# A change to a kernel

A Trainium2 kernel in Tile. Each change is traced through the code before it is run; then its result is given, and at the end why.

## The inputs

From the reference program:

~~~python
D_MODEL = 1024
BATCH = 1
SEQ = 512
DEPTH = 2
CHUNK = 64
MEM_LEN = 256
N_MIXERS = 2
N_A = (DEPTH + 1) // 2
N_B = DEPTH // 2
D_LRU = D_MODEL // 2
LRU_BLOCKS = 8
LRU_BLK = D_LRU // LRU_BLOCKS
CONV_WIDTH = 4
LRU_C = 8.0
FOX_HEADS = 8
FOX_HD = 64
FOX_WIDTH = FOX_HEADS * FOX_HD
Q_BLOCK = 128
XA_HEADS = 4
XA_HD = 128
XA_WIDTH = XA_HEADS * XA_HD
D_FF = 4 * D_MODEL
EPS = 1e-6
NEG_INF = -1e30
D_RWKV = D_MODEL // 2
HEAD_SIZE = 64
N_HEADS = D_RWKV // HEAD_SIZE
D_DECAY_LORA = max(32, int(round(1.8 * D_MODEL ** 0.5 / 32)) * 32)
D_AAA_LORA = max(32, int(round(1.8 * D_MODEL ** 0.5 / 32)) * 32)
D_MV_LORA = max(32, int(round(0.7 * D_MODEL ** 0.5 / 32)) * 32)
D_GATE_LORA = max(32, int(round(0.6 * D_MODEL ** 0.8 / 32)) * 32)
D_POOL = D_MODEL // 2
POOL_WINDOWS = (2, 4, 8, 16)
N_POOL_GROUPS = len(POOL_WINDOWS)
POOL_GROUP = D_POOL // N_POOL_GROUPS
D_FF_2 = ((8 * D_MODEL // 3 + 255) // 256) * 256
N_IN = N_SHIFT + D_POOL + 2 * D_MODEL
def setup_inputs(seed=0):
    out = dict(first_inputs(seed))
    for name, value in second_inputs(seed + 1).items():
        if name != "x":
            out[name + "_2"] = value
    return out
def setup_inputs(seed=0):
    import zlib
    import numpy as np
    out = dict(_drawn_inputs(seed))
    spreads = {}
    factors = {'norm_mem': 8.0,
     'xa_q_gain': 8.0,
     'xa_k_gain': 8.0,
     'b_rgate': 8.0,
     'b_igate': 8.0,
     'fox_q_gain': 8.0,
     'fox_k_gain': 8.0,
     'norm1_g_2': 3.423,
     'v_down_2': 5.148,
     'mu_v_2': 8.0,
     'w_up_2': 8.0,
     'a0_2': 8.0,
     'a_up_2': 3.713,
     'v0_2': 41.435,
     'v_up_2': 5.525,
     'k_k_2': 35.336,
     'k_a_2': 5.481,
     'r_k_2': 2.855,
     'lnx_g_2': 7.761,
     'lnx_b_2': 64.0,
     'pool_scale_2': 5.754,
     'norm2_g_2': 7.276}
    for name, (base, spread) in spreads.items():
        noise = np.random.default_rng([zlib.crc32(name.encode()), seed]).standard_normal(out[name].shape)
        drawn = base * np.exp(spread * noise) if base else spread * noise
        out[name] = __import__('jax').numpy.asarray(drawn.astype(out[name].dtype))
    for name, factor in factors.items():
        out[name] = (out[name] * factor).astype(out[name].dtype)
    return out
~~~

## The kernel

This version passes the check below. Parts that the changes do not touch are left out, as marked.

~~~python
import math
from contextlib import ExitStack, contextmanager
import concourse.bass as bass
import concourse.tile as tile
from concourse import mybir
from concourse._compat import with_exitstack
F32 = mybir.dt.float32
F32R = mybir.dt.float32r
BF16 = mybir.dt.bfloat16
I32 = mybir.dt.int32
I8 = mybir.dt.int8
AF = mybir.ActivationFunctionType
ALU = mybir.AluOpType
AX = mybir.AxisListType
PSUM = bass.MemoryType.PSUM
DRAM = bass.MemoryType.DRAM
P = 128
S = 512
D = 1024
KT = D // P
NTT = S // P
MEM = 256
FF = 4096
FF2 = 2816
EPS = 1e-6
EPS_GN = 64e-5
NEG = -1e30
# ... lines 28 to 43 left out
PARAMS, NPARAM = _param_layout()
CONSTS = dict(ident=(0, 128), tri=(128, 128), bones=(256, 128), rowm=(384, 2), invpos=(386, 16), m32=(402, 4))
CONSTS_B = dict(maskS=(0, 384), rst=(384, 512), identb=(896, 128), negb=(1024, 128))
class Net:
    def __init__(self, ctx, tc, aps):
# ... lines 49 to 51 left out
        self.const = ctx.enter_context(tc.tile_pool(name="const", bufs=1))
        self.keep = ctx.enter_context(tc.tile_pool(name="keep", bufs=1))
        self.kept = {"x": 8, "h": 16, "a": 16}
        self.kept.update(wst=3, w=4)
        self.pools, self.bufs = {}, {}
        self.params = self.const.tile([P, NPARAM], F32, tag="params", name="params")
        nc.sync.dma_start(out=self.params, in_=aps["params"])
        self.consts = self.const.tile([P, 406], F32, tag="consts", name="consts")
        for n, (o, w) in CONSTS.items():
            setattr(self, n, self.consts[:, o : o + w])
        self.smtag, self.ns = "sm", "ns"
        self.tail = self.mrs = None
        self.wpool = self.sqpool = False
        self.ones = self.const.tile([P, P], F32, tag="ones", name="ones")
        nc.vector.memset(self.ones, 1.0)
        self.ones_b = self.const.tile([P, 32], BF16, tag="ones_b", name="ones_b")
        nc.vector.memset(self.ones_b, 1.0)
    def nm(self, s):
        self.n += 1
        return f"{s}{self.n}"
    @contextmanager
    def stage(self, name, sbuf, psum):
        tc = self.tc
        with tc.tile_pool(name=name, bufs=1, reuse_waits="tile") as sp, \
             tc.tile_pool(name=name + "s", bufs=5, reuse_waits="tile") as self.sp, \
             tc.tile_pool(name=name + "p", bufs=1, space=PSUM, reuse_waits="tile") as pp:
            self.pools = {**{t: sp for t in sbuf}, **{t: pp for t in psum}}
            self.bufs = {**sbuf, **psum}
            self.wn = 0
            yield
    def t(self, tag, dt=F32, cols=512):
        while isinstance(self.bufs.get(tag), str):
            tag = self.bufs[tag]
        if tag in self.kept:
            return self.keep.tile([P, cols], dt, tag=tag, name=self.nm(tag), bufs=self.kept[tag])
        return self.pools[tag].tile([P, cols], dt, tag=tag, name=self.nm(tag), bufs=self.bufs[tag])
    def tr(self, tag):
        return self.t(tag, F32R)
    @contextmanager
    def smalls(self, tag):
        old, self.smtag = self.smtag, tag
        yield
        self.smtag = old
    def small(self, cols, name="sm", dt=F32, tag=None, bufs=None):
        tag = tag or self.smtag
        bufs = 4 if bufs is None and tag in ("hs", "ns") else bufs
        t = self.sp.tile([P, max(cols, 32)], dt, tag=tag, name=self.nm(name), bufs=bufs)
        return t[:, :cols]
    def par(self, name, k=None):
        o, w = PARAMS[name]
        if k is None:
            return self.params[:, o : o + w]
        return self.params[:, o + k : o + k + 1]
    def split_into(self, hi, lo, src, pool=False):
        self.nc.scalar.copy(hi, src)
        return (self.nc.gpsimd if pool else self.nc.vector).tensor_tensor(out=lo, in0=src, in1=hi.bitcast(F32), op=ALU.subtract)
    def split(self, src, tag):
        hi, lo = self.tr(tag), self.tr(tag)
        self.split_into(hi, lo, src)
        return hi, lo
    def gain_split(self, src, gain, hi, lo):
        nc = self.nc
        nc.scalar.activation(hi, src, AF.Copy, scale=gain)
        nc.vector.scalar_tensor_tensor(out=lo, in0=src, scalar=gain, in1=hi.bitcast(F32), op0=ALU.mult,
                                       op1=ALU.subtract)
    def wload(self, src, tag=None):
        n = src.shape[1]
        st = self.t("wst", F32, 1024)
        tags = ("w", "w", "wx", "wx") if "wx" in self.bufs else ("w",)
        if tag is None:
            tag = tags[self.wn % len(tags)]
            self.wn += 1
            hi, lo = self.t(tag, F32R, 1024), self.t(tag, F32R, 1024)
        else:
            hi, lo = self.tr(tag), self.tr(tag)
        self.nc.sync.dma_start(out=st[:, :n], in_=src)
        self.split_into(hi[:, :n], lo[:, :n], st[:, :n], self.wpool)
        return hi, lo
    def mm3(self, out, lhi, llo, rhi, rlo, start, stop):
        nc = self.nc
        nc.tensor.matmul(out, lhsT=lhi, rhs=rhi, start=start, stop=False)
        nc.tensor.matmul(out, lhsT=lhi, rhs=rlo, start=False, stop=False)
        self.last_mm = nc.tensor.matmul(out, lhsT=llo, rhs=rhi, start=False, stop=stop)
    def dense(self, blocks, rhs, evac):
        nk = len(rhs)
        for i, b in enumerate(blocks):
            whi, wlo = self.wload(b)
            ps = self.t("mm")
            for k in range(nk):
                c = slice(k * P, (k + 1) * P)
                self.mm3(ps, whi[:, c], wlo[:, c], rhs[k][0], rhs[k][1], k == 0, k == nk - 1)
            evac(i, ps)
    def dense_tok(self, blocks, lhs, ntt, evac):
        ws = [self.wload(b) for b in blocks]
        nk = 2 * len(blocks)
        for tt in range(ntt):
            t = slice(tt * P, (tt + 1) * P)
            ps = self.t("mm")
            for k in range(nk):
                whi, wlo = ws[k // 2]
                c = slice(k % 2 * 512, k % 2 * 512 + 512)
                self.mm3(ps, lhs[k][0][:, t], lhs[k][1][:, t], whi[:, c], wlo[:, c], k == 0, k == nk - 1)
            evac(tt, ps)
    def rsqrt(self, src, n, scale=1.0, eps=0.0, floor=None):
        nc = self.nc
        m = self.small(n, "rm")
        if floor is None:
# ... lines 159 to 170 left out
        return y
    def mean_sq(self, acc, n, np_):
        ss = np_[:, 0:n]
        for tt in range(n):
            self.nc.tensor.matmul(ss[:, tt : tt + 1], lhsT=acc[:, tt * P : (tt + 1) * P], rhs=self.ones[:, 0:1],
                                  start=True, stop=True)
        return self.rsqrt(ss, n, 1.0 / D, EPS)
    def bcast(self, rs, n, out):
        for tt in range(n):
            self.nc.tensor.matmul(out[:, tt * P : (tt + 1) * P], lhsT=rs[:, tt : tt + 1].to_broadcast([P, P]),
                                  rhs=self.ident, start=True, stop=True)
    def add_sq(self, acc, x, first):
        nc = self.nc
        sq = acc if first else self.t("sq")[:, : x.shape[1]]
        nc.scalar.activation(sq, x, AF.Square)
        if not first:
            (nc.gpsimd if self.sqpool else nc.vector).tensor_tensor(out=acc, in0=acc, in1=sq, op=ALU.add)
    def boundary(self, gain, shift=None, tag="h", out=None):
        nc = self.nc
        tail, self.tail = self.tail, None
        h = None if out else [(self.tr(tag), self.tr(tag)) for _ in range(KT)]
        held = {}
        for half in range(2):
            cols = slice(half * 256, half * 256 + 256)
            order = list(range(KT))
            nw = tail["spare"] if tail else 0
            if half and tail:
                nres = (4 if "wx" in self.bufs else 2) + nw
                order = order[KT - nres :] + order[: KT - nres]
            for n, j in enumerate(order):
                if tail:
                    if half and n < nres:
                        whi, wlo = held[j]
                    else:
                        whi, wlo = held[j] = self.wload(tail["blocks"][j], "a" if j < nw else None)
                    ps = self.t("mm")[:, :256]
                    nk = len(tail["rhs"])
                    for k, (rhi, rlo) in enumerate(tail["rhs"]):
                        c = slice(k * P, (k + 1) * P)
                        self.mm3(ps, whi[:, c], wlo[:, c], rhi[:, cols], rlo[:, cols], k == 0, k == nk - 1)
                    self.add_x(j, ps, tail["gain"], cols)
                if n == 0:
                    acc = self.t("acc")[:, :256]
                self.add_sq(acc, self.x[j][:, cols], n == 0)
            np_ = self.t("np")
            with self.smalls(self.ns):
                rs = self.mean_sq(acc, 2, np_)
            bc = np_[:, 256:]
            self.bcast(rs, 2, bc)
            for k, x in enumerate(self.x):
                t = self.t("hn")[:, :256]
                nc.vector.scalar_tensor_tensor(out=t, in0=x[:, cols], scalar=gain[:, k : k + 1], in1=bc, op0=ALU.mult,
                                               op1=ALU.mult)
                if out:
                    out(k, cols, t)
                    continue
                hi, lo = h[k][0][:, cols], h[k][1][:, cols]
                if shift is None:
                    self.last = self.split_into(hi, lo, t)
                else:
                    sh = shift[:, k : k + 1]
                    nc.scalar.activation(hi, t, AF.Identity, bias=sh)
                    self.last = nc.vector.scalar_tensor_tensor(out=lo, in0=t, scalar=sh, in1=hi.bitcast(F32), op0=ALU.add,
                                                   op1=ALU.subtract)
        return h
    def dense_first(self, blocks, rhs, evac, tags, ws=None):
        nk = len(rhs)
        ws = [self.wload(b) for b in blocks] if ws is None else ws
        pss = [self.t(tags[i]) for i in range(len(blocks))]
        for half in range(2):
            cols = slice(half * 256, half * 256 + 256)
            for w, ps in zip(ws, pss):
                for k in range(nk):
                    c = slice(k * P, (k + 1) * P)
                    whi, wlo = w
                    if isinstance(w, list):
                        (whi, wlo), c = w[k // 4], slice(k % 4 * P, k % 4 * P + P)
                    self.mm3(ps[:, cols], whi[:, c], wlo[:, c], rhs[k][0][:, cols], rhs[k][1][:, cols], k == 0,
                             k == nk - 1)
        for i, ps in enumerate(pss):
            evac(i, ps)
    def add_x(self, j, ps, gain=None, cols=slice(0, S)):
        nc = self.nc
        x = self.x[j][:, cols]
        if gain is None:
            nc.vector.tensor_tensor(out=x, in0=ps, in1=x, op=ALU.add)
        else:
            nc.vector.scalar_tensor_tensor(out=x, in0=ps, scalar=gain[:, j : j + 1], in1=x, op0=ALU.mult, op1=ALU.add)
    def mlp1(self, l):
        nc = self.nc
        self.sqpool = True
        with self.stage(f"m{l}", dict(WMLP, acc=2, sq=2, hn=3, t=2, ast=3, ada=2, adp=6), dict(np=1, mm=7)):
            h = self.boundary(self.par(f"norm_mlp{l}"))
            for g in range(4):
                act = []
                def evac(i, ps):
                    t = self.t("t")
                    nc.scalar.activation(t, ps, AF.Relu)
                    hi, lo = self.tr("a"), self.tr("a")
                    nc.scalar.activation(hi, t, AF.Square)
                    nc.vector.tensor_tensor(out=t, in0=t, in1=t, op=ALU.mult)
                    nc.vector.tensor_tensor(out=lo, in0=t, in1=hi.bitcast(F32), op=ALU.subtract)
                    act.append((hi, lo))
                w = self.a["w_mlp_in"][l, g * 8 : g * 8 + 8]
                if g == 0:
                    self.dense_first([w[i] for i in range(4)], h, evac, ["mm"] * 4)
                for i in range(4 if g == 0 else 0, 8):
                    self.dense([w[i]], h, evac)
                    if i in (2, 6) and g:
                        self.ada_piece(l, 3 * g + i // 4)
                    if i in (4, 6) and not g:
                        with self.tc.issue_after(self.last.ins):
                            self.ada_piece(l, i // 4 - 1 if i == 4 else 1)
                if g == 3:
                    self.ada_piece(l, 11)
                    self.tail = dict(blocks=[self.a["w_mlp_out"][l, g, j] for j in range(8)], rhs=act, gain=None, spare=0)
                    break
                for j in range(8):
                    self.dense([self.a["w_mlp_out"][l, g, j]], act, lambda _, ps: self.add_x(j, ps))
                    if j == 2:
                        self.ada_piece(l, 3 * g + 2)
    def head_norm(self, src, H, hd, tag, scale=None):
        nc = self.nc
        raw = self.t("raw")
        if scale is None:
            nc.scalar.copy(raw, src)
        else:
            nc.scalar.activation(raw, src, AF.Copy, scale=scale)
        sq = self.t("hsq")
        nc.scalar.activation(sq, raw, AF.Square)
        with self.smalls("hs"):
            ss = self.small(H, "hss")
            nc.vector.tensor_reduce(out=ss, in_=sq.rearrange("p (h d) -> p h d", h=H), axis=AX.X, op=ALU.add)
            rs = self.rsqrt(ss, H, 1.0 / hd, EPS)
        t = self.t(tag)
        nc.vector.tensor_tensor(out=t.rearrange("p (h d) -> p h d", h=H), in0=raw.rearrange("p (h d) -> p h d", h=H),
                                in1=rs.unsqueeze(2).to_broadcast([P, H, hd]), op=ALU.mult)
        return t
    def transpose_cols(self, toks, c, tag="tp"):
        ps = self.t(tag)
        for tt, t in enumerate(toks):
            self.nc.tensor.transpose(ps[:, tt * P : (tt + 1) * P], t[:, c * P : (c + 1) * P], self.ident)
        return ps
    def mem_load(self, l):
        nc = self.nc
        g = self.par(f"norm_mem{l}")
        h, acc = [], None
        for k in range(0, KT, 2):
            t = self.t("mem")
            nc.sync.dma_start(out=t.rearrange("p (a m) -> p a m", a=2),
                              in_=self.a["memT"][k * P : (k + 2) * P, :].rearrange("(a p) m -> p a m", p=P))
            hi, lo = self.tr("mh"), self.tr("mh")
            for j in range(2):
                c = slice(j * MEM, (j + 1) * MEM)
                self.gain_split(t[:, c], g[:, k + j : k + j + 1], hi[:, c], lo[:, c])
                h.append((hi[:, c], lo[:, c]))
            if self.mrs is None:
                acc = acc if k else self.t("macc")
                self.add_sq(acc, t, k == 0)
        if self.mrs is None:
            np_ = self.t("np")
            nc.vector.tensor_tensor(out=acc[:, :MEM], in0=acc[:, :MEM], in1=acc[:, MEM:], op=ALU.add)
            self.mrs = self.const.tile([P, 2], F32, tag="mrs", name="mrs")
            with self.smalls(self.ns):
                nc.vector.tensor_copy(self.mrs, self.mean_sq(acc, 2, np_))
        return h
    def mem_kv(self, l, h):
        nc = self.nc
        kn, vt = [], []
        for n in range(2):
            pss = [self.t("mm") for _ in range(2)]
            for kb in range(4):
                whi, wlo = self.wload(self.a["w_mem_kv"][l, n, kb])
                for j in range(2):
                    k, c = 2 * kb + j, slice(j * 512, j * 512 + 512)
                    for tt in range(2):
                        t = slice(tt * P, (tt + 1) * P)
                        self.mm3(pss[tt], h[k][0][:, t], h[k][1][:, t], whi[:, c], wlo[:, c], k == 0, k == KT - 1)
            for tt in range(2):
                rs = self.mrs[:, tt : tt + 1]
                if n == 0:
                    kn.append(self.head_norm(pss[tt], 4, P, "mtn", rs))
                else:
                    v = self.t("vm")
                    nc.scalar.activation(v, pss[tt], AF.Copy, scale=rs)
                    vt.append(v)
        khi, klo = [self.tr("kv") for _ in range(2)], [self.tr("kv") for _ in range(2)]
        for hd in range(4):
            ps = self.transpose_cols(kn, hd)
            c = slice((hd % 2) * MEM, (hd % 2 + 1) * MEM)
            self.gain_split(ps[:, :MEM], self.par(f"xa_k{l}"), khi[hd // 2][:, c], klo[hd // 2][:, c])
        return khi, klo, vt
    def cross(self, l, qn, kv):
        nc = self.nc
        khi, klo, vt = kv
        g = self.small(1, "xg")
        nc.vector.tensor_scalar(out=g, in0=self.par(f"xa_q{l}"), scalar1=1.0 / math.sqrt(P), scalar2=None, op0=ALU.mult)
        q = []
        for hd in range(4):
            ps = self.transpose_cols(qn, hd)
            hi, lo = self.tr("qk"), self.tr("qk")
            self.gain_split(ps, g, hi, lo)
            q.append((hi, lo))
        os = []
        for tt in range(NTT):
            t = slice(tt * P, (tt + 1) * P)
            sums = self.small(4, "sums")
            pts = []
            for hp in range(2):
                sc = self.t("sc")
                for j in range(2):
                    hd = 2 * hp + j
                    c = slice(j * MEM, (j + 1) * MEM)
                    self.mm3(sc[:, c], q[hd][0][:, t], q[hd][1][:, t], khi[hp][:, c], klo[hp][:, c], True, True)
                nm = self.small(2, "nm")
                nc.vector.tensor_reduce(out=nm, in_=sc.rearrange("p (h m) -> p h m", h=2), axis=AX.X, op=ALU.max,
                                        negate=True)
                pr = self.t("pr")
                for j in range(2):
                    c = slice(j * MEM, (j + 1) * MEM)
                    nc.scalar.activation(pr[:, c], sc[:, c], AF.Exp, bias=nm[:, j : j + 1],
                                         accum_out=sums[:, 2 * hp + j : 2 * hp + j + 1])
                pt = self.t("pt")
                for b in range(4):
                    c = slice(b * P, (b + 1) * P)
                    nc.tensor.transpose(pt[:, c], pr[:, c], self.ident)
                prt = self.t("prt")
                nc.vector.tensor_copy(prt, pt)
                pts.append(prt)
            po = self.t("po")
            for hd in range(4):
                c = slice(hd * P, (hd + 1) * P)
                for mt in range(2):
                    b = 2 * (hd % 2) + mt
                    nc.tensor.matmul(po[:, c], lhsT=pts[hd // 2][:, b * P : (b + 1) * P], rhs=vt[mt][:, c],
                                     start=mt == 0, stop=mt == 1)
            rinv = self.small(4, "rinv")
            nc.vector.reciprocal(rinv, sums)
            o = self.t("os")
            nc.vector.tensor_tensor(out=o.rearrange("p (h d) -> p h d", h=4), in0=po.rearrange("p (h d) -> p h d", h=4),
                                    in1=rinv.unsqueeze(2).to_broadcast([P, 4, P]), op=ALU.mult)
            os.append(o)
        return self.feat(os)
    def feat(self, os):
        o = [(self.tr("a"), self.tr("a")) for _ in range(4)]
        for half in range(2):
            cols = slice(half * 256, half * 256 + 256)
            for i in range(4):
                ps = self.t(("tp", "sc")[i % 2])[:, :256]
                for tt in range(2):
                    self.nc.tensor.transpose(ps[:, tt * P : (tt + 1) * P], os[2 * half + tt][:, i * P : (i + 1) * P],
                                             self.ident)
                self.split_into(o[i][0][:, cols], o[i][1][:, cols], ps)
        return o
    def w_out(self, l, ymix, ymem):
        w = self.a["w_out"]
        self.dense([w[l, j][:, :512] for j in range(8)], ymix, self.add_x)
        self.tail = dict(blocks=[w[l, j][:, 512:] for j in range(8)], rhs=ymem, gain=None, spare=4)
    def softplus_neg(self, src, n):
        nc = self.nc
# ... lines 431 to 449 left out
    def rglru(self, l):
        nc = self.nc
        with self.stage("rg", dict(WTOK, tmp=4, acc=1, macc="raw", sq="tmp", raw=2, hsq="raw", r="tmp", g="tmp", th="tmp",
                                   sb="tmp", tn=4, mem="tn", mtn="tn", mh="qk", qk=8, kv=4, vm="a", wr="a", us=4, z=4,
                                   os="z", sa=4, pr=2, prt=2, bc="acc"),
                        dict(mm=2, tp=2, np="tp", sc=2, pt=1, po=1)):
            self.rglru_body(l)
    def rglru_body(self, l):
# ... lines 458 to 507 left out
        for i in range(4):
# ... lines 509 to 519 left out
            zs.append(z)
        self.wpool = True
        kv = self.mem_kv(l, mh)
        qn = []
# ... lines 524 to 531 left out
        for i in range(4):
# ... lines 533 to 535 left out
            nc.vector.tensor_tensor_scan(out=us[i], data0=zs[i], data1=b, initial=0.0, op0=ALU.mult, op1=ALU.add)
        self.wpool = False
        ymix = []
        def evac_g(i, ps):
            g = self.t("g")
            nc.vector.tensor_tensor(out=g, in0=ps, in1=bc, op=ALU.mult)
            nc.scalar.activation(g, g, AF.Gelu_apprx_tanh)
            nc.vector.tensor_tensor(out=g, in0=g, in1=us[i], op=ALU.mult)
            ymix.append(self.split(g, "a"))
        ymem = self.cross(l, qn, kv)
        self.dense([self.a["w_in_a_g"][i] for i in range(4)], h, evac_g)
        self.w_out(l, ymix, ymem)
    def fox(self, l):
        self.sqpool = False
        with self.stage("fx", dict(WTOK, tmp=3, acc="tmp", sq="tmp", hn="tmp", raw="tmp", hsq="tmp", ct="tmp", tn=4,
                                   mem="tn", mtn="tn", mh="a", macc="tmp", qk=16, kv=4, vm="a", crow=1, clhs=2, pr=2, prt=2, os=4),
                        dict(np="tp", mm=2, tp=1, sc=3, pt=1, po=1)):
            self.fox_body(l)
    def fox_body(self, l):
        nc = self.nc
        h = self.boundary(self.par(f"norm_mix{l}"))
        cb = self.small(256, "cb", BF16, "cb", 1)
        st = self.t("clhs")
        nc.sync.dma_start(out=st[:, :256], in_=self.a["consts_b"][:, 896:1152])
        nc.gpsimd.tensor_copy(cb, st[:, :256])
        identb, negb = cb[:, :P], cb[:, P:]
        tokw = self.a["w_in_b_tok"]
        wf, wfs = self.t("clhs"), self.tr("clhs")
        wfh, wfl = wfs[:, 0:64], wfs[:, 64:128]
        nc.sync.dma_start(out=wf[:, :64], in_=self.a["w_f"])
        self.split_into(wfh, wfl, wf[:, :64])
        gq = self.small(1, "gq", tag="gq", bufs=1)
        nc.vector.tensor_scalar(out=gq, in0=self.par("fox_q"), scalar1=0.125, scalar2=None, op0=ALU.mult)
        qk = []
        def project(n, gain):
            tn = []
            self.dense_tok([tokw[n, kb] for kb in range(4)], h, NTT,
                           lambda tt, ps: tn.append(self.head_norm(ps, 8, 64, "tn")))
            lst = []
            for i in range(4):
                hi, lo = self.tr("qk"), self.tr("qk")
                self.gain_split(self.transpose_cols(tn, i), gain, hi, lo)
                lst.append((hi, lo))
            qk.append(lst)
# ... lines 580 to 602 left out
        clo = self.small(32, "clo")
        nc.vector.tensor_tensor(out=clo, in0=pc[:, :32], in1=chi.bitcast(F32), op=ALU.subtract)
        cvs = [c.rearrange("p (t h) -> p t h", h=8) for c in (chi.bitcast(F32), clo)]
        crow, clhs = None, []
# ... lines 607 to 628 left out
        def evac_v(tt, ps):
            v = self.t("a")
            nc.scalar.copy(v, ps)
            vt.append(v)
        self.dense_tok([tokw[2, kb] for kb in range(4)], h, NTT, evac_v)
        os = []
        for qb in range(NTT):
            t = slice(qb * P, (qb + 1) * P)
# ... lines 637 to 640 left out
            for hd in range(8):
                i, r = hd // 2, slice((hd % 2) * 64, (hd % 2) * 64 + 64)
                r32 = slice(hd % 4 * 32, hd % 4 * 32 + 32)
                sc = self.t("sc")
                self.mm3(sc[:, :nn], q[i][0][r, t], q[i][1][r, t], k[i][0][r, :nn], k[i][1][r, :nn], True, False)
                nc.tensor.matmul(sc[:, :nn], lhsT=clhs[hd // 4][r32, t], rhs=crow[r32, :nn], start=False, stop=False)
                nc.tensor.matmul(sc[:, t], lhsT=identb, rhs=negb, start=False, stop=True)
                nm = self.small(1, "fnm")
                nc.vector.tensor_reduce(out=nm, in_=sc[:, :nk], axis=AX.X, op=ALU.max, negate=True)
                pr = self.t("pr")
                nc.scalar.activation(pr[:, :nk], sc[:, :nk], AF.Exp, bias=nm, accum_out=sums[:, hd : hd + 1])
                pt = self.t("pt")
                for b in range(qb + 1):
                    c = slice(b * P, (b + 1) * P)
                    nc.tensor.transpose(pt[:, c], pr[:, c], self.ident)
                prt = self.t("prt")
                if hd % 2:
                    nc.scalar.copy(prt[:, :nk], pt[:, :nk])
                else:
                    nc.vector.tensor_copy(prt[:, :nk], pt[:, :nk])
                for b in range(qb + 1):
                    nc.tensor.matmul(po[:, hd * 64 : hd * 64 + 64], lhsT=prt[:, b * P : (b + 1) * P],
                                     rhs=vt[b][:, hd * 64 : hd * 64 + 64], start=b == 0, stop=b == qb)
            rinv = self.small(8, "frinv")
            nc.vector.reciprocal(rinv, sums)
            o = self.t("os")
            nc.vector.tensor_tensor(out=o.rearrange("p (h d) -> p h d", h=8),
                                    in0=po.rearrange("p (h d) -> p h d", h=8),
                                    in1=rinv.unsqueeze(2).to_broadcast([P, 8, 64]), op=ALU.mult)
            os.append(o)
        kv = self.mem_kv(l, self.mem_load(l))
        self.dense_tok([tokw[3, kb] for kb in range(4)], h, NTT,
                       lambda tt, ps: xqn.append(self.head_norm(ps, 4, P, "tn")))
        ymix = self.feat(os)
        ymem = self.cross(l, xqn, kv)
        self.w_out(l, ymix, ymem)
    def ada_setup(self):
        nc = self.nc
        self.cact = self.const.tile([P, 8], F32, tag="cact", name="cact")
        nc.scalar.activation(self.cact, self.par("c2"), AF.Silu)
        self.mod = [self.const.tile([P, 48], F32, tag=f"mod{l}", name=f"mod{l}") for l in range(2)]
    def ada_piece(self, l, q):
        nc = self.nc
        acc = self.t("ada")
        for kp in range(4):
            st = self.t("ast", F32, 1024)
            nc.sync.dma_start(out=st, in_=self.a["ada_w"][l, q, kp])
            for j in range(2):
                k = 2 * kp + j
                w = st[:, j * 512 : (j + 1) * 512]
                if k == 0:
                    nc.vector.tensor_scalar(out=acc, in0=w, scalar1=self.cact[:, 0:1], scalar2=None, op0=ALU.mult)
                else:
                    nc.vector.scalar_tensor_tensor(out=acc, in0=w, scalar=self.cact[:, k : k + 1], in1=acc,
                                                   op0=ALU.mult, op1=ALU.add)
        parts = [self.t("adp", BF16) for _ in range(3)]
        for n, p in enumerate(parts):
            nc.scalar.copy(p, acc)
            if n < 2:
                nc.vector.tensor_tensor(out=acc, in0=acc, in1=p, op=ALU.subtract)
        ps = self.t("np")
        for j in range(4):
            for n, p in enumerate(parts):
                nc.tensor.matmul(ps[:, j : j + 1], lhsT=p[:, j * P : (j + 1) * P], rhs=self.ones_b[:, 0:1],
                                 start=n == 0, stop=n == 2)
        c = slice(q * 4, q * 4 + 4)
        nc.vector.tensor_tensor(out=self.mod[l][:, c], in0=ps[:, :4], in1=self.par(f"ada_b{l}")[:, c], op=ALU.add)
    def mod_part(self, l, i):
        return self.mod[l][:, i * 8 : (i + 1) * 8]
    def mod_gain(self, l, i, g):
        t = self.small(8, "mg", tag="mg", bufs=2)
        self.nc.vector.scalar_tensor_tensor(out=t, in0=self.mod_part(l, i), scalar=1.0, in1=self.par(g), op0=ALU.add,
                                            op1=ALU.mult)
        return t
    def mlp2(self, l):
        nc = self.nc
        ht, at = ("a", "h") if l == 0 else ("h", "a")
        with self.stage(f"g{l}", dict(WMLP, acc=2, sq=2, hn=3, t=3), dict(np=1, mm=7)):
            h = self.boundary(self.mod_gain(l, 4, f"norm2_{l}"), self.mod_part(l, 3), ht)
            gt2 = self.mod_part(l, 5)
            gu = self.a["w_gu"]
            for g, (a, b) in enumerate(((0, 8), (8, 16), (16, 22))):
                act, box = [], []
                def evac(j, ps):
                    box.append(ps)
                    if len(box) == 2:
                        t = self.t("t")
                        nc.scalar.activation(t, box[0], AF.Silu)
                        nc.vector.tensor_tensor(out=t, in0=t, in1=box[1], op=ALU.mult)
                        act.append(self.split(t, at))
                        box.clear()
                if g == 0:
                    self.dense_first([gu[l, 0], gu[l, 22], gu[l, 1], gu[l, 23]], h, evac, ["mm"] * 4)
                for i in range(a if g else 2, b):
                    self.dense([gu[l, i], gu[l, 22 + i]], h, evac)
                wd = [self.a[f"w_down{g}"][l, j] for j in range(8)]
                if g == 2:
                    self.tail = dict(blocks=wd, rhs=act, gain=gt2, spare=0)
                else:
                    self.dense(wd, act, lambda j, ps: self.add_x(j, ps, gt2))
    def rwkv_consts(self):
        nc = self.nc
        self.maskS, self.rst = self.t("maskS", I8, 384), self.t("rst", BF16)
        for t, name in ((self.maskS, "maskS"), (self.rst, "rst")):
            o, n = CONSTS_B[name]
            st = self.t("E")
            nc.sync.dma_start(out=st[:, :n], in_=self.a["consts_b"][:, o : o + n])
            nc.gpsimd.tensor_copy(t, st[:, :n])
        self.xbuf = []
        for i in range(3):
            t = self.small(P, "xbuf", tag="xbuf", bufs=3)
            nc.gpsimd.memset(t, 0.0)
            self.xbuf.append(t)
        self.xn = 0
    def rwkv_scb(self):
        self.scbuf, self.d32 = [], []
        for n, tag, cols, lst in ((2, "d32", 256, self.d32), (2, "scb", 1536, self.scbuf)):
            for _ in range(n):
                t = self.t(tag, F32, cols)
                self.nc.gpsimd.memset(t, 0.0)
                lst.append(t.rearrange("p (c t) -> p c t", c=4))
    def shifted(self, ps, l, m, tag):
        nc = self.nc
        o = self.t(tag)
        nc.scalar.activation(o, ps, AF.Copy, scale=self.nmu[:, m : m + 1])
        nc.vector.scalar_tensor_tensor(out=o[:, 1:], in0=ps[:, : S - 1], scalar=self.par(f"mu{l}", m), in1=o[:, 1:],
                                       op0=ALU.mult, op1=ALU.add)
        return o
    def lora_decay(self, l, wa):
        nc = self.nc
        sub = lambda o, a, b: nc.vector.tensor_tensor(out=o, in0=a, in1=b.bitcast(F32), op=ALU.subtract)
        st = self.t("wst", F32, 1024)
        nc.sync.dma_start(out=st, in_=self.a["wa_up"][l])
        w, a, lo = [self.tr(self.at) for _ in range(3)]
        nc.scalar.copy(w, st[:, :512])
        nc.scalar.copy(a, st[:, 512:])
        h0, h1 = slice(0, 64), slice(64, 128)
        sub(lo[h0], st[h0, :512], w[h0])
        sub(lo[h1], st[h1, 512:], a[h1])
        xs = []
        for s, d in ((h0, h1), (h1, h0)):
# ... lines 782 to 784 left out
            xs.append(x)
        return dict(w=(w, lo, xs[0], h0), a=(a, lo, xs[1], h1))
    def lora_small(self, l, n, src):
        nc = self.nc
        st = self.t("wst", F32, 1024)[0:96, :512]
        nc.sync.dma_start(out=st, in_=self.a["gv_up1"][l, n])
        w, x = self.tr(self.at), self.tr(self.at)
        nc.scalar.copy(w[0:96, :], st)
        nc.vector.tensor_tensor(out=w[64:96, :], in0=st[64:96], in1=w[64:96, :].bitcast(F32), op=ALU.subtract)
        s = src[32 * n : 32 * n + 32, :]
        nc.scalar.copy(x[0:32, :], s)
        nc.scalar.copy(x[64:96, :], s)
        nc.vector.tensor_tensor(out=x[32:64, :], in0=s, in1=x[0:32, :].bitcast(F32), op=ALU.subtract)
        return w, x
    def mm_decay(self, out, op, fc):
        w, lo, x, r = op
        nc = self.nc
        nc.tensor.matmul(out, lhsT=w[:, fc], rhs=x, start=True, stop=False)
        nc.tensor.matmul(out, lhsT=lo[r, fc], rhs=x[r, :], start=False, stop=True)
    def wkv_prep(self, l, i, r, k, v, lora):
# ... lines 805 to 816 left out
        mid = c4(cum)[:, :, 63:64]
        tt(sx[:, :, 1:], c4(cum), mid.to_broadcast([P, 4, P]), ALU.subtract)
        nc.vector.tensor_scalar(out=sx[:, :, 0:1], in0=mid, scalar1=-1.0, scalar2=None, op0=ALU.mult)
        ex, ei = ext("ex"), sx
# ... lines 821 to 829 left out
        if l == 1:
# ... lines 831 to 835 left out
            nc.sync.dma_start(out=d, in_=self.vd[fc, :])
            tt(d, d, v, ALU.subtract)
            tt(d, d, sv, ALU.mult)
            tt(v, v, d, ALU.add)
# ... lines 840 to 843 left out
        sq = self.t("s0")
# ... lines 845 to 876 left out
        for src in (v, ka, be):
# ... lines 878 to 910 left out
    def wkv_prod(self, o):
# ... lines 912 to 914 left out
        for j in range(2):
            r0 = slice(j * 64, j * 64 + 64)
            for c in range(4):
# ... lines 918 to 922 left out
                self.last_cp = nc.vector.copy_predicated(self.scbuf[j][:, c, :], self.maskS, p[:, :384])
    def wkv_levels(self, o, last):
        nc = self.nc
        lq, ec = o["lq"], o["ec"]
# ... lines 927 to 970 left out
    def wkv_diag(self, low):
        nc = self.nc
        B, n = 32, 32
        lb = self.dram.tile([n * B * B], F32, tag="lb", name=self.nm("lb"), bufs=2)
# ... lines 975 to 983 left out
        eng = nc.gpsimd
# ... lines 985 to 990 left out
        xb = self.dram.tile([n * B * B], F32, tag="xb", name=self.nm("xb"), bufs=2)
# ... lines 992 to 1046 left out
    def wkv_out(self, l, i, o, lora):
# ... lines 1048 to 1054 left out
        nc.vector.tensor_scalar(out=sm, in0=sm, scalar1=1.0 / 64, scalar2=None, op0=ALU.mult)
        tt(g8(y), g8(y), sm.unsqueeze(2).to_broadcast([P, 8, 64]), ALU.subtract)
        sq = self.t("yt")
        nc.scalar.activation(sq, y, AF.Square)
        sv = self.small(8, "gv")
        nc.vector.tensor_reduce(out=sv, in_=g8(sq), axis=AX.X, op=ALU.add)
        rs = self.rsqrt(sv, 8, 1.0 / 64, EPS_GN)
        tt(g8(y), g8(y), rs.unsqueeze(2).to_broadcast([P, 8, 64]), ALU.mult)
# ... lines 1063 to 1072 left out
        return self.split(ya, self.at)
    def pool(self, g, ps):
        nc = self.nc
        z, src = self.t("s2"), None
        nc.scalar.copy(z, ps)
        src = z
# ... lines 1079 to 1086 left out
        nc.vector.scalar_tensor_tensor(out=o[:, w:], in0=src[:, w:], scalar=1.0 / w, in1=z[:, w:], op0=ALU.mult,
                                       op1=ALU.subtract)
        nc.vector.tensor_tensor(out=o[:, :w], in0=src[:, :w], in1=self.invpos[:, :w], op=ALU.mult)
        nc.vector.tensor_tensor(out=o[:, :w], in0=o[:, :w], in1=z[:, :w], op=ALU.subtract)
        return o
    def pool_mm(self, l, g, o, poolw):
        py = self.t("pp")
        self.nc.tensor.matmul(py, lhsT=poolw[:, g * P : (g + 1) * P], rhs=o, start=True, stop=True)
        hi, lo = (self.tr(t) for t in (("E", "E"), ("y", "gt"), (self.at,) * 2, (self.at,) * 2)[g])
        self.gain_split(py, self.par(f"pool_s{l}", g), hi, lo)
        return hi, lo
    def rwkv(self, l):
        nc = self.nc
        self.sqpool = False
        with self.stage(f"rw{l}", dict(WRW, acc="s1", sq="s0", hn="s2", maskS=1, rst=1, scb=2, dg=2, d32=2, lp=4, lq=4, ext=2, rkv=4,
                                       s0=2, s1=1, s2=2, s3=1, al=2, rho=2, be=1, ka=1, tok=6, E=2, D=2, z=2,
                                       y=1, yt="s2", gt=1),
                        dict(mm=2, np="pp", pp=2, inv=3, ch=1)):
            self.rwkv_body(l)
    def rwkv_body(self, l):
# ... lines 1107 to 1120 left out
        nc.sync.dma_start(out=poolw, in_=self.a["pool_w"][l])
        sh = []
        evac_s = lambda i, ps: sh.append(self.shifted(ps, l, 12 + i, at))
        blocks = [w[l, 12 + i] for i in range(3)]
        ws = [self.wload(blocks[0]), self.wload(blocks[1])]
        st = self.t("wst", F32, 1024)
        nc.sync.dma_start(out=st, in_=blocks[2])
        parts = [(self.tr("tok"), self.tr("tok")) for _ in range(2)]
        for i, (hi, lo) in enumerate(parts):
            self.split_into(hi, lo, st[:, i * 512 : i * 512 + 512])
        ws.append(parts)
        self.dense_first(blocks, h, evac_s, ["inv"] * 3, ws)
        self.rwkv_scb()
        wa, gl0, gl1 = sh
        nc.scalar.activation(wa[0:64, :], wa[0:64, :], AF.Tanh)
        nc.scalar.activation(gl0, gl0, AF.Sigmoid)
# ... lines 1137 to 1139 left out
        def pooled(g, ps):
            po.append(self.pool(g, ps))
            if g:
                yb.append(self.pool_mm(l, g - 1, po[g - 1], poolw))
        self.dense([w[l, 15 + g] for g in range(2)], h, pooled)
        lora = dict(self.lora_decay(l, wa), gl0=gl0, gup0=gup0, g=self.lora_small(l, 0, gl1))
        if l == 1:
            lora["v"] = self.lora_small(l, 1, gl1)
        self.dense([w[l, 15 + g] for g in range(2, 4)], h, lambda g, ps: pooled(2 + g, ps))
        def rkv_dense(i):
            o = []
            self.dense([w[l, 4 * j + i] for j in range(3)], h,
                       lambda j, ps: o.append(self.shifted(ps, l, 4 * j + i, "rkv")))
            return o
        def evac_b(j, ps):
            t = self.t("x")
            nc.scalar.copy(t, ps)
            mixed.append(t)
# ... lines 1158 to 1161 left out
        def evac_g1(j, ps):
            t = self.t("gt")
            nc.scalar.activation(t, ps, AF.Sigmoid)
            nc.vector.tensor_tensor(out=mixed[j], in0=mixed[j], in1=t, op=ALU.mult)
        gate, out = [], []
        def evac_g0(j, ps):
            t = self.t(("rkv", "rkv", "rkv", "rkv", "be", "ka", "s1", "s3")[j])
            nc.scalar.activation(t, ps, AF.Sigmoid)
            gate.append(t)
        def evac_a(j, ps):
            t = gate[j]
            nc.vector.tensor_tensor(out=t, in0=t, in1=ps, op=ALU.mult)
            nc.vector.tensor_tensor(out=t, in0=t, in1=mixed[j], op=ALU.add)
            out.append(self.split(t, ht))
# ... lines 1176 to 1179 left out
        self.wkv_prod(o)
        g1(0, 2)
        for i in range(4):
            if i < 3:
                nxt = self.wkv_prep(l, i + 1, *rkv, lora)
            with self.tc.issue_after(self.last_mm.ins):
                self.wkv_levels(o, i == 3)
            if i < 3:
                g1(2 * i + 2, 2 * i + 4)
            else:
                g0(4, 6)
            self.wkv_chain(o)
            if i < 3:
                self.wkv_prod(nxt)
            ya.append(self.wkv_out(l, i, o, lora))
            if i < 2:
                rkv = rkv_dense(i + 2)
            if i == 2:
                g0(0, 4)
            o = nxt
        g0(6, 8)
        self.dense([self.a["proj_a"][l, j] for j in range(8)], ya, evac_a)
        self.x = []
        for k in range(KT):
            t = self.t("x")
            nc.sync.dma_start(out=t, in_=self.xd[k * P : (k + 1) * P, :])
            self.x.append(t)
        self.tail = dict(blocks=[self.a["w_out2"][l, j] for j in range(8)], rhs=out, gain=gt1, spare=0)
    def final(self):
        nc = self.nc
        with self.stage("fin", dict(WMLP, acc=2, sq=2, hn=6), dict(np=1, mm=7)):
            self.boundary(self.par("final_g"), out=lambda k, cols, t: nc.sync.dma_start(
                out=self.a["out"][k * P : (k + 1) * P, cols], in_=t))
    def dump(self):
        nc = self.nc
        with self.stage("fin", dict(WMLP, acc=2, sq=2, hn=6), dict(np=1, mm=7)):
            self.boundary(self.par("final_g"), out=lambda k, cols, t: None)
            for k in range(KT):
                nc.sync.dma_start(out=self.a["out"][k * P : (k + 1) * P, :], in_=self.x[k])
    def load_x(self):
        self.nc.sync.dma_start(out=self.consts, in_=self.a["consts"])
        self.x = []
        for k in range(KT):
            t = self.t("x")
            self.nc.sync.dma_start(out=t, in_=self.a["xT"][k * P : (k + 1) * P, :])
            self.x.append(t)
WMLP = dict(wx=4)
WTOK = dict(wx=4)
WRW = dict()
ALL = ("rglru0", "mlp1_0", "fox1", "mlp1_1", "rwkv0", "mlp2_0", "rwkv1", "mlp2_1")
def program(ctx, tc, aps, stages=ALL):
    net = Net(ctx, tc, aps)
    dram = ctx.enter_context(tc.tile_pool(name="dram", bufs=1, space=DRAM))
    net.dram = dram
    net.xd = dram.tile([D, S], F32, tag="xd", name="xd")
    net.vd = dram.tile([512, S], F32, tag="vd", name="vd")
    if stages[0] != "rglru0":
        net.load_x()
    net.ada_setup()
    for l in range(2):
        if (f"rwkv{l}" in stages or f"mlp2_{l}" in stages) and f"mlp1_{l}" not in stages:
            with net.stage(f"ada{l}", dict(ast=4, ada=2, adp=6), dict(np=1)):
                for q in range(12):
                    net.ada_piece(l, q)
    if "rwkv1" in stages and "rwkv0" not in stages:
        net.nc.sync.dma_start(out=net.vd, in_=aps["vfirstT"])
# ... lines 1246 to 1251 left out
def _blocks(w, cols=P):
    import numpy as np
    k, n = w.shape
    return np.ascontiguousarray(
        w.reshape(k // P, P, n // cols, cols).transpose(2, 1, 0, 3).reshape(n // cols, P, (k // P) * cols))
def _tok_blocks(w):
    import numpy as np
    k, n = w.shape
    return np.ascontiguousarray(
        w.reshape(k // 256, 2, P, n // 512, 512).transpose(3, 0, 2, 1, 4).reshape(n // 512, k // 256, P, 1024))
def _blockdiag(w):
    import numpy as np
    o = np.zeros((P, 4, P), w.dtype)
    for b in range(8):
        r = slice((b % 2) * 64, (b % 2 + 1) * 64)
        o[r, b // 2, r] = w[b]
    return o.reshape(P, 512)
def _constants():
# ... lines 1270 to 1272 left out
    for g in range(2):
        for j in range(4):
            for b, v in ((0, 1), (8, 1), (16, -1), (24, -1)):
                rowm[32 * j + 4 * g + j + b, g] = v
    c = dict(ident=p == t, tri=t >= p, bones=p // 64 == t // 64, rowm=rowm,
             invpos=np.broadcast_to(1.0 / np.arange(1, 17), (P, 16)),
             m32=p // 32 == np.arange(4)[None])
    f32 = np.concatenate([c[k] for k in CONSTS], axis=1).astype(np.float32)
    mask = np.concatenate([t >= p, t > p, t >= p], axis=1)
    rst = np.broadcast_to(np.arange(S) % P != 0, (P, S))
    cb = dict(maskS=mask, rst=rst, identb=p == t, negb=np.where(t > p, NEG, 0.0))
    f32b = np.concatenate([cb[k] for k in CONSTS_B], axis=1).astype(np.float32)
    eye = np.repeat(np.eye(32, dtype=np.float32).reshape(8, 4, 32).transpose(1, 0, 2).reshape(4, 256), 32, axis=0)
    return f32, f32b, np.ascontiguousarray(eye)
def layout(inp):
# ... lines 1288 to 1291 left out
    def put(name, v):
        o, w = PARAMS[name]
        v = np.asarray(v).reshape(-1)
        n = -(-v.size // P)
        buf = np.zeros(n * P, v.dtype)
        buf[: v.size] = v
        par[:, o : o + n] = buf.reshape(n, P).T
# ... lines 1299 to 1310 left out
    put("fox_q", np.tile(f["fox_q_gain"][0], 2))
    put("fox_k", np.tile(f["fox_k_gain"][0], 2))
# ... lines 1313 to 1322 left out
    for l in range(2):
# ... lines 1324 to 1334 left out
        wa.append(np.concatenate([np.tile(g["w_up"][l], (2, 1)), np.tile(g["a_up"][l], (2, 1))], axis=1))
        vu = g["v_up"][0] if l else np.zeros((32, 512), w.dtype)
        gv1.append(np.stack([np.tile(v, (3, 1)) for v in (g["g_up"][l][128:], vu)]))
# ... lines 1338 to 1353 left out
    out["w_mlp_in"] = np.stack([_blocks(f["w_mlp_in"][l]) for l in range(2)])
    out["w_mlp_out"] = np.stack(
        [np.stack([_blocks(f["w_mlp_out"][l, g * 1024 : (g + 1) * 1024]) for g in range(4)]) for l in range(2)])
    out["w_in_a"] = _tok_blocks(f["w_in_a"][0][:, :512])
    out["w_in_a_g"] = _blocks(f["w_in_a"][0][:, 512:1024])
# ... lines 1359 to 1364 left out
def tile_net(ctx: ExitStack, tc: tile.TileContext, names, *args):
    program(ctx, tc, dict(zip(names, args)))
def kernel(**inputs):
    import concourse.bacc as _bacc
# ... lines 1369 to 1375 left out
    for name, a in lay.items():
        arrays[f"in_{name}_dram"] = a
        args.append(nc.dram_tensor(f"in_{name}_dram", a.shape, _mybir.dt.from_np(a.dtype), kind="ExternalInput").ap())
    args.append(nc.dram_tensor("out_0_dram", (D, S), F32, kind="ExternalOutput").ap())
    with _tile.TileContext(nc) as tc:
        tile_net(tc, list(lay) + ["out"], *args)
    r = _run(nc, [arrays], core_ids=[0])
    return _np.ascontiguousarray(r.results[0]["out_0_dram"].T)[None]
~~~

## The check

Each version is built for the chip and then run in the instruction-level simulator with its race detector on. The run must end, and the outputs must be finite and agree with the reference within bounds. A version can fail by a data race, a semaphore race, a deadlock, NaN or inf, wrong values, a read of memory that it has not written, or a refusal by the build. The simulator fills memory that was never written with NaN and refuses most reads of bytes that still belong to an earlier tile. Tile gives a tile its slot at its first write; tiles of one tag take their slots in the order in which the code first writes them, while other ready work may be reordered; a deadlock over slots is found when the kernel is built. The race detector takes semaphore waits and drains, with what follows from them, as order. Queue order serves between TensorE's matmuls and transposes, except in the row-tile case below; on another engine it does not order a compute instruction's write after an earlier compute instruction's read, whatever the distance. It also counts as data races, when nothing orders them, two engines on one PSUM bank and 32-partition quadrant, reads included; two matmuls from different row tiles of one tiling mode into one bank and quadrant; and two Pool instructions in which different Q7 cores both read or both write the same 16 partitions, the cores being counted from each operand's start partition. A wait on an engine's compute instruction covers its earlier compute instructions. Most reads of SBUF or PSUM bytes last written under another tensor's name are refused, padding included.

## Change 1, to the kernel above

~~~diff
--- before.py
+++ after.py
@@ -104,7 +104,8 @@
         return self.params[:, o + k : o + k + 1]
     def split_into(self, hi, lo, src, pool=False):
         self.nc.scalar.copy(hi, src)
-        return (self.nc.gpsimd if pool else self.nc.vector).tensor_tensor(out=lo, in0=src, in1=hi.bitcast(F32), op=ALU.subtract)
+        eng = self.nc.gpsimd if pool else self.nc.vector
+        return eng.tensor_tensor(out=lo, in0=src, in1=hi.bitcast(F32), op=ALU.subtract)
     def split(self, src, tag):
         hi, lo = self.tr(tag), self.tr(tag)
         self.split_into(hi, lo, src)
@@ -125,7 +126,10 @@
         else:
             hi, lo = self.tr(tag), self.tr(tag)
         self.nc.sync.dma_start(out=st[:, :n], in_=src)
-        self.split_into(hi[:, :n], lo[:, :n], st[:, :n], self.wpool)
+        step = n if "wx" in self.bufs else 512
+        for o in range(0, n, step):
+            c = slice(o, o + step)
+            self.split_into(hi[:, c], lo[:, c], st[:, c], self.wpool)
         return hi, lo
     def mm3(self, out, lhi, llo, rhi, rlo, start, stop):
         nc = self.nc
@@ -230,8 +234,8 @@
                 else:
                     sh = shift[:, k : k + 1]
                     nc.scalar.activation(hi, t, AF.Identity, bias=sh)
-                    self.last = nc.vector.scalar_tensor_tensor(out=lo, in0=t, scalar=sh, in1=hi.bitcast(F32), op0=ALU.add,
-                                                   op1=ALU.subtract)
+                    self.last = nc.vector.scalar_tensor_tensor(out=lo, in0=t, scalar=sh, in1=hi.bitcast(F32),
+                                                               op0=ALU.add, op1=ALU.subtract)
         return h
     def dense_first(self, blocks, rhs, evac, tags, ws=None):
         nk = len(rhs)
@@ -280,10 +284,11 @@
                         self.ada_piece(l, 3 * g + i // 4)
                     if i in (4, 6) and not g:
                         with self.tc.issue_after(self.last.ins):
-                            self.ada_piece(l, i // 4 - 1 if i == 4 else 1)
+                            self.ada_piece(l, i // 2 - 2)
                 if g == 3:
                     self.ada_piece(l, 11)
-                    self.tail = dict(blocks=[self.a["w_mlp_out"][l, g, j] for j in range(8)], rhs=act, gain=None, spare=0)
+                    wd = [self.a["w_mlp_out"][l, g, j] for j in range(8)]
+                    self.tail = dict(blocks=wd, rhs=act, gain=None, spare=0)
                     break
                 for j in range(8):
                     self.dense([self.a["w_mlp_out"][l, g, j]], act, lambda _, ps: self.add_x(j, ps))
@@ -668,10 +673,10 @@
                                     in0=po.rearrange("p (h d) -> p h d", h=8),
                                     in1=rinv.unsqueeze(2).to_broadcast([P, 8, 64]), op=ALU.mult)
             os.append(o)
+        ymix = self.feat(os)
         kv = self.mem_kv(l, self.mem_load(l))
         self.dense_tok([tokw[3, kb] for kb in range(4)], h, NTT,
                        lambda tt, ps: xqn.append(self.head_norm(ps, 4, P, "tn")))
-        ymix = self.feat(os)
         ymem = self.cross(l, xqn, kv)
         self.w_out(l, ymix, ymem)
     def ada_setup(self):
@@ -1207,12 +1212,12 @@
         self.tail = dict(blocks=[self.a["w_out2"][l, j] for j in range(8)], rhs=out, gain=gt1, spare=0)
     def final(self):
         nc = self.nc
-        with self.stage("fin", dict(WMLP, acc=2, sq=2, hn=6), dict(np=1, mm=7)):
+        with self.stage("fin", dict(WMLP, acc=2, sq=2, hn=8), dict(np=1, mm=7)):
             self.boundary(self.par("final_g"), out=lambda k, cols, t: nc.sync.dma_start(
                 out=self.a["out"][k * P : (k + 1) * P, cols], in_=t))
     def dump(self):
         nc = self.nc
-        with self.stage("fin", dict(WMLP, acc=2, sq=2, hn=6), dict(np=1, mm=7)):
+        with self.stage("fin", dict(WMLP, acc=2, sq=2, hn=8), dict(np=1, mm=7)):
             self.boundary(self.par("final_g"), out=lambda k, cols, t: None)
             for k in range(KT):
                 nc.sync.dma_start(out=self.a["out"][k * P : (k + 1) * P, :], in_=self.x[k])
~~~

### Trace

1. The diff, hunk by hunk.
- `split_into`: the engine choice is named `eng`; same instructions.
- `wload`: the split runs in column pieces of `step`; touches tags `wst`, `w`, `wx`, `a`, slices `c`.
- `boundary`: line wrapping only.
- `mlp1`: `ada_piece` index becomes `i // 2 - 2`; `tail` blocks go through `wd`.
- `fox_body`: `ymix = self.feat(os)` moves ahead of `mem_load`, `mem_kv` and `dense_tok`; touches kept tag `a` (16 slots), `os`, PSUM `tp`, `sc`.
- `final`, `dump`: `hn` goes from 6 to 8 buffers.

2. `split_into` and `boundary`: operands, ops and the returned instruction are identical text, so `self.last` is unchanged.

3. `wload` step. `WMLP` and `WTOK` hold `wx=4`, so rg, fx, m, g and fin get `step = n`: one trip, `slice(0, n)`, as before. `WRW = dict()`, so the rw stages get 512. The ada stage calls only `ada_piece`, which does not use `wload`.

4. Can `slice(o, o + 512)` pass column n in rw and read unwritten `st`? The widths n are needed.
- `w[l, ...]` blocks are contracted against `h` (8 pairs, `c` up to `slice(896, 1024)`): n = 1024, trips o = 0 and 512, covering 0:512 and 512:1024.
- `proj_a` against `ya` (4 entries) and the pooled projection against `yb` (4 groups): n = 512, one trip 0:512, matching `dma_start(out=st[:, :n])`.
- The tail that rw inherits: rwkv0 follows mlp1_1, `w_mlp_out[l, 3, j]` from 1024 rows, n = 1024. rwkv1 follows mlp2_0, `w_down2` with rhs `act` from `(16, 22)`, 6 pairs, so `nk` = 6 and the block spans 6 × 128 = 768 columns.

5. The 768 case. `mlp2(0)` sets `self.tail = dict(blocks=wd, rhs=act, gain=gt2, spare=0)` at g == 2. The next stage in `ALL` is rwkv1, whose `boundary` calls `self.wload(tail["blocks"][j], None)` with `self.bufs` of rw1, without `wx`. The rwkv call of `boundary` and the layout of `w_down2` are in left-out lines; `h` in `rwkv_body` and the separate name `w_down{g}` per group fit a `boundary` call and a narrower third group. With n = 768: o = 0 gives 0:512; o = 512 gives `slice(512, 1024)`, unclamped to n. The tiles are 1024 wide (`self.t("wst", F32, 1024)`), so the slice is in bounds, but the DMA wrote only `st[:, :768]`. `nc.scalar.copy(hi[:, 512:1024], st[:, 512:1024])` reads columns 768:1024, 1024 bytes per partition, which this tile never received. With `wst=3` they hold an earlier `wst` tile's data under another name: a refused read, at run time, provided the build succeeds.

6. The tail in `final` also has n = 768, but fin has `wx`, so `step` = 768 and `slice(0, 768)` matches the DMA.

7. `ada_piece` index: i = 4 gave `4 // 4 - 1` = 0 and now gives `4 // 2 - 2` = 0; i = 6 gave 1 and now gives `6 // 2 - 2` = 1. `wd` is the same list.

8. Tag `a` in fox: can the moved `feat` exhaust the 16 slots? Allocations in the new order:
- On entry: mlp1_0's tail rhs `act`, 8 pairs = 16 tiles, released once `boundary` finishes its matmuls.
- `evac_v`: 4 tiles `vt`, last read by the `po` matmuls of qb = 3, which need no slot of `a`.
- `feat(os)`: `[(self.tr("a"), self.tr("a")) for _ in range(4)]`, 8 tiles, last read in `w_out` by `self.dense(..., ymix, self.add_x)`.
- `mem_load`: `mh="a"`, k = 0, 2, 4, 6, a hi and lo each: 8 tiles. Total live: 8 + 8 = 16.
- `mem_kv`: `vm="a"`, 2 tiles at n == 1.

9. Do the `vm` tiles get slots? They are the 17th and 18th. Each is first written by `activation(v, pss[tt], AF.Copy, scale=rs)`, after all n = 1 matmuls on `pss[tt]`. Those matmuls are the last readers of `mh`: k = 0..7 over `h[k]`. Both `pss` tiles fit `mm=2`; the n = 0 pair is released by `head_norm` through `raw` (`tmp`) and `mtn` (`tn`), with no `a` slot needed. So `mh` tiles free as kb advances (pair 0 after kb = 0 of n = 1), without depending on `vm`. If a slot goes from the free pool, `vm` takes a released `mh` slot.

10. Would strict rotation change this? Sequence: vt 1–4, ymix 5–12, mh 13–20, vm 21–22. Under rotation mh 17–20 would reuse vt's slots and vm 21 would reuse ymix 5, whose reader in `w_out` needs an `mm` slot, and both are held by the n = 1 `pss` tiles until `vm` is written: a cycle. Against rotation: in the passing order vt 1–4, mh 5–12, vm 13–14, ymix 15–22, ymem 23–30, and ymem 29–30 would reuse vm's slots after the `po` matmuls, which also works, so that code does not separate the two. `rglru` mixes long-lived and short-lived tiles on `a` as well, but its deciding lines are left out. Slots are given at first write with only first-write order fixed, which points to a free pool.

11. Then `cross`. Live on `a`: ymix 8 + vm 2 = 10. `feat` inside `cross` needs 8 more: 18 if `vm` were still held. Its first write comes from transposes of `os[0]`, `os[1]`; half 0 writes all 8 tiles. Six slots are free, so i = 0..2 proceed; i = 3 needs the `vm` slots, released after the `po` matmuls of tt = 3. Those need `os` slots: `os=4`, and the fox `os` tiles are released by the earlier `feat`. PSUM `sc=3` keeps room if one is held by `feat`. The same count of 8 + 2 + 8 stood in the old order, where ymix was also live through `cross`, and tt = 3 does not depend on any ymem tile. No cycle.

12. `feat` reads `os[0..3]`, all written by the `tensor_tensor` in the qb loop before the move point. Its `tp` and `sc` tiles are whole banks of their own, Vector and Scalar accesses to one tile being ordered by the framework. `np="tp"` is not taken in `mem_load`, as `self.mrs` was set in rglru.

13. `hn` 6 to 8 in fin: 2 × 2 KiB more. Keep pool: x 16, h 32, a 32, wst 12, w 16 = 108 KiB; fin: wx 16, acc 4, sq 4, hn 16 = 40 KiB. About 150 KiB against the roughly 208 KiB usable per partition that the Trainium skill "SBUF — State Buffer" gives.

14. Weighing. The slot pressure on `a` in fox reaches exactly 16 and resolves through `mh` releases if slots come from a free pool; a build-time deadlock remains a lesser possibility and would be met first. The read in step 5 occurs on every schedule once rwkv1 loads `w_down2` blocks of 768 columns: `st[:, 512:1024]` covers 256 columns the DMA never wrote. The forecast is a refused read of another tile's bytes.

Verdict before the run: it reads memory that it has not written, or goes out of bounds (chance of passing: 6 in 100).

### Result

The version read memory that it had not written, or went out of bounds.

~~~text
RuntimeError: Attempt to read data for sbuf tensor wst3497_17811 (id: 2757) accessed memory that's potentially conflicting with
  - wst3462_17674 (line 86, id: 2725)
~~~

## Trying a fix

Step 5 found it: the refused tensor `wst3497_17811` is the staging tile `st` of `wload` in a stage without `wx`, and `wst3462_17674` is an earlier tile of tag `wst` on the same slot. The step of 512 must end at column n, in `slice(o, o + step)`.

~~~diff
--- before.py
+++ after.py
@@ -129,5 +129,5 @@
         step = n if "wx" in self.bufs else 512
         for o in range(0, n, step):
-            c = slice(o, o + step)
+            c = slice(o, min(o + step, n))
             self.split_into(hi[:, c], lo[:, c], st[:, c], self.wpool)
         return hi, lo
~~~

With the end held to n, a 768-column block is split as 0:512 and 512:768, exactly the columns that the DMA wrote and the matmuls read; widths 512 and 1024 keep their pieces. The build already got through, so the order of tag `a` in `fox_body` gave no slot deadlock. What remains is a later fault that the stopped run hid, such as a race in `final`, which seems unlikely. Chance of passing: 91 in 100.

The patched version passed the check.

The patched version passed, which confirms that holding the slice end to n removes the refused read; it was not run on a chip. The patch cures the fault and gives up nothing: pieces of at most 512 columns remain where `wx` is absent, and the rest of the change stands. That the block is 768 columns wide still rests on left-out lines. The moved `self.feat(os)` and `hn=8` passed along with it, not tested alone.

## Why change 1 failed

The rule comes from the check: most reads of bytes last written under another tensor's name are refused. Before the change, one `[:, :n]` bounded the DMA, the copy and the subtraction alike, so no width could part them.

On a chip the values would not suffer (not run): the slice stays inside the 1024-wide tiles, and the matmuls in `boundary` read `whi[:, c]` and `wlo[:, c]` only up to `slice(640, 768)`. Only the checker objects.

The trace in hindsight. Step 5 decided it, and the run bears it out.

Steps 4 and 5 rested on left-out lines: the block widths, the `boundary` call in `rwkv_body` and the layout of `w_down2`. The message and the clamp in the repair show that some n is not a multiple of 512, which fits the inferred 768. Step 10 rested on a guess about how slots are handed out, and step 13 gave a partial sum.

The result settles the doubt of steps 8 to 11 and 14. The build found no slot cycle on `a`, and the patched version keeps the moved `self.feat(os)` and `hn=8`, so the suspected deadlock is not a fault.

To carry over. When one operation over `[:, :n]` becomes a loop of fixed-width pieces, list every n that reaches it, including a tail deferred from the previous stage, and check that the last piece ends at n and not at the tile's width.
